# A change to a kernel

A Trainium2 kernel in Tile. Each change is traced through the code before it is run; then its result is given, and at the end why.

## The inputs

From the reference program:

~~~python
D_MODEL = 1024
BATCH = 1
SEQ = 512
DEPTH = 2
CHUNK = 64
EPS = 1e-6
CONV_W = 4
N_BRANCH = 4
BR_WIDTH = D_MODEL // 2
RG_BLOCKS = 8
RG_BLOCK = BR_WIDTH // RG_BLOCKS
RG_C = 8.0
SSD_HEAD_DIM = 64
SSD_HEADS = BR_WIDTH // SSD_HEAD_DIM
SSD_GROUPS = 2
SSD_HPG = SSD_HEADS // SSD_GROUPS
SSD_STATE = 128
SSD_XBC = BR_WIDTH + 2 * SSD_GROUPS * SSD_STATE
ML_HEADS = 4
ML_HEAD_DIM = BR_WIDTH // ML_HEADS
RET_HEADS = 4
RET_QK_DIM = 64
RET_V_DIM = BR_WIDTH // RET_HEADS
ROPE_BASE = 10000.0
IN_WIDTHS = (
    BR_WIDTH, BR_WIDTH,
    SSD_XBC, BR_WIDTH, SSD_HEADS,
    BR_WIDTH, BR_WIDTH, BR_WIDTH, BR_WIDTH, BR_WIDTH,
    ML_HEADS, ML_HEADS,
    RET_HEADS * RET_QK_DIM, RET_HEADS * RET_QK_DIM,
    BR_WIDTH, BR_WIDTH,
    N_BRANCH * D_MODEL,
)
W_IN = sum(IN_WIDTHS)
SPLIT_POINTS = tuple(int(v) for v in np.cumsum(IN_WIDTHS)[:-1])
kernel_name = 'hybrid_rglru_ssd_mlstm_retention_encoder'
_first_inputs = setup_inputs
_narrow_inputs = setup_inputs
~~~

The reference program's inputs, by name, type and shape:

~~~text
x: float32 [1, 512, 1024]
norm_g: float32 [2, 1024]
w_in: float32 [2, 1024, 10768]
a_conv_w: float32 [2, 4, 512]
a_conv_b: float32 [2, 512]
a_gate_a_w: float32 [2, 8, 64, 64]
a_gate_a_b: float32 [2, 512]
a_gate_x_w: float32 [2, 8, 64, 64]
a_gate_x_b: float32 [2, 512]
a_lambda: float32 [2, 512]
b_conv_w: float32 [2, 4, 1024]
b_conv_b: float32 [2, 1024]
b_dt_bias: float32 [2, 8]
b_a_log: float32 [2, 8]
b_d_skip: float32 [2, 8]
b_norm_g: float32 [2, 512]
c_i_bias: float32 [2, 4]
c_f_bias: float32 [2, 4]
c_norm_g: float32 [2, 512]
d_norm_g: float32 [2, 512]
w_branch: float32 [2, 4, 512, 1024]
w_out: float32 [2, 1024, 1024]
final_norm_g: float32 [1024]
~~~

## The kernel

This version passes the check below. Parts that the changes do not touch are left out, as marked.

~~~python
import math
from contextlib import ExitStack
import concourse.bass as bass
import concourse.tile as tile
from concourse import mybir
from concourse._compat import with_exitstack
F32 = mybir.dt.float32
F32R = mybir.dt.float32r
AF = mybir.ActivationFunctionType
ALU = mybir.AluOpType
AX = mybir.AxisListType
L = 2
S = 512
D = 1024
P = 128
NT = S // P
W = 512
EPS = 1e-6
KT = D // P
OFF = {}
_o = 0
for _n, _w in (("ax", 512), ("az", 512), ("xbc", 1024), ("bz", 512), ("dt", 8),
# ... lines 23 to 27 left out
BLOCKS = (
    [("cv", 1)]
    + [("ax", b) for b in range(2)]
    + [("xbc", b) for b in range(4)]
    + [("cq", b) for b in range(2)]
    + [("bz", None)]
    + [("ck", b) for b in range(2)]
    + [("az", b) for b in range(2)]
)
ORDER = (0, 1, 3, 2)
def plan():
    u = []
    def proj(name, b, w=256):
        for h in range(2):
            u.append(("in", OFF[name] + 256 * b, h))
    def proj7(name, b):
        for h in range(2):
            u.append(("in7", OFF[name] + 256 * b, h))
    def merge(n):
        for b in range(4):
            proj7("g", 4 * n + b)
            u.append(("br", n, 256 * b))
    def wide(*names):
        for name in names:
            for q in range(4):
                u.append(("in4", OFF[name], q))
    for name, b in BLOCKS:
        if b is None:
            wide(name)
        else:
            proj(name, b)
    wide("dq", "dv", "co")
    for n in ORDER:
        merge(n)
        if n in (0, 1):
            for b in range(2):
                proj7(("dz", "cz")[n], b)
    for q in range(4):
        u.append(("out4", 0, q))
    for b in range(2, 4):
        for h in range(2):
            u.append(("out", 256 * b, h))
    return u
PLAN = plan()
NU = len(PLAN)
WARM = 14
C_ID, C_TRI, C_MID, C_NEG, C_DE, C_CD, C_KD, C_N = (
    0, 128, 256, 384, 512, 516, 518, 522)
D_DM, D_DS, D_COS, D_SIN, D_N = 0, 512, 768, 1024, 1280
(G_NORM, G_ACW, G_ACB, G_ABA, G_ABX, G_LAM, G_BCW, G_BCB, G_BN, G_CN, G_DN, G_N) = (
    0, 8, 24, 28, 32, 36, 40, 72, 80, 84, 88, 92)
@with_exitstack
def body(ctx, tc, x_in, wu, wz, ag, pp, br, fg, cst, cstd, out, xs, rows):
    nc = tc.nc
    mm, V, A, G = nc.tensor.matmul, nc.vector, nc.scalar, nc.gpsimd
    cp = ctx.enter_context(tc.tile_pool(name="cp", bufs=1))
    lp = ctx.enter_context(tc.tile_pool(name="lp", bufs=1))
    wp = ctx.enter_context(tc.tile_pool(name="wp", bufs=1))
    hp = ctx.enter_context(tc.tile_pool(name="hp", bufs=1))
    sp = ctx.enter_context(tc.tile_pool(name="sp", bufs=1))
    pm = ctx.enter_context(tc.tile_pool(name="pm", bufs=4, space=bass.MemoryType.PSUM))
    px = ctx.enter_context(tc.tile_pool(name="px", bufs=8 - 4, space=bass.MemoryType.PSUM))
    NH = 36
    NTR = 10
    NTM = 5
    uid = [0]
    def nm(s):
        uid[0] += 1
        return f"{s}_{uid[0]}"
    def heap(name, shape=(P, 512), dt=F32):
        return hp.tile(list(shape), dt, name=nm(name), tag="h", bufs=NH)
    def tran(name, shape=(P, 512), dt=F32):
        return hp.tile(list(shape), dt, name=nm(name), tag="t", bufs=NTR)
    def tmain(name, shape=(P, 512), dt=F32):
        return hp.tile(list(shape), dt, name=nm(name), tag="tm", bufs=NTM)
    def small(name, shape, bufs=2):
        return sp.tile(list(shape), F32, name=nm(name), tag=name, bufs=bufs)
    def psm(shape=(P, 512)):
        return pm.tile(list(shape), F32, name=nm("pm"), tag="pm")
    def psx(shape=(P, 512)):
        return px.tile(list(shape), F32, name=nm("px"), tag="px")
    def bc(ap, n):
        return ap.unsqueeze(len(ap.shape)).to_broadcast(list(ap.shape) + [n])
    def bc1(ap, n):
        sh = list(ap.shape)
        return ap.unsqueeze(1).to_broadcast([sh[0], n] + sh[1:])
    c = cp.tile([P, C_N], F32, name="cst_sb")
    ident = c[:, C_ID:C_ID + P]
    tri = c[:, C_TRI:C_TRI + P]
    mid = c[:, C_MID:C_MID + P]
    neg = c[:, C_NEG:C_NEG + P]
    prm = [cp.tile([P, G_N], F32, name=f"pp{l}") for l in range(L)]
    brd = [cp.tile([P, 32], F32, name=f"br{l}") for l in range(L)]
    xt = {}
    def load(dst, src):
        tc.keep_in_program_order(nc.sync.dma_start(dst, src))
    def load_x(src, t, h, q=None):
        xt[t, h] = heap("x")
        tc.keep_in_program_order((q or nc.sync).dma_start(
            xt[t, h], src[t * P:(t + 1) * P, h * 512:(h + 1) * 512]))
    ones = cp.tile([P, P], F32, name="ones")
    mhalf = cp.tile([P, 16], F32, name="mhalf")
    phalf = cp.tile([P, 1], F32, name="phalf")
    ptiny = cp.tile([P, 1], F32, name="ptiny")
    pscale = cp.tile([P, 1], F32, name="pscale")
    cd = cp.tile([P, D_N], F32, name="cstd_sb")
    sD = cp.tile([P, 2, 2, P], F32, name="sD")
    ng0 = cp.tile([P, KT], F32, name="ng0")
    junk1 = cp.tile([P, 1], F32, name="junk1")
    with tc.high_priority():
        load_x(x_in, 0, 0)
        load_x(x_in, 0, 1, nc.scalar)
        tc.keep_in_program_order(nc.scalar.dma_start(ident, cst[:, C_ID:C_ID + P]))
        tc.keep_in_program_order(nc.scalar.dma_start(ng0, pp[0][:, G_NORM:G_NORM + KT]))
        V.memset(ones, 1.0)
        tc.keep_in_program_order(A.activation(junk1, ones[:, 0:1], AF.Square))
        G.memset(mhalf, -0.5)
        warm = psx([P, P])
        for _ in range(WARM):
            mm(warm, ones, ones, start=True, stop=True)
    agw0 = heap("agw")
    def late_loads():
        load(prm[0], pp[0])
        load(c[:, P:], cst[:, P:])
        load(agw0, ag[0])
        load(cd, cstd)
        for l in range(1, L):
            load(prm[l], pp[l])
            load(brd[l], br[l:l + 1, :].to_broadcast([P, 32]))
        G.memset(sD, 0.0)
        G.memset(phalf, 0.5)
        G.memset(ptiny, 1e-17)
        G.memset(pscale, 20.0 * math.log(2.0))
    class Stream:
        def __init__(self):
            self.nxt = 0
            self.ready = {}
            self.raw = []
            self.held = None
        def load(self):
# ... lines 168 to 170 left out
            with tc.high_priority():
                if r < 2:
                    n = 4 * 272
                    src = wz[l, r]
                else:
                    n = 1024
                    src = wu[l * NU + r - 2]
                if i < 2:
                    raw = wp.tile([P, n], F32, name=nm("wr"), tag=("wh", "wl")[i], bufs=4)
                else:
                    raw = wp.tile([P, n], F32, name=nm("wr"), tag="wr", bufs=3)
# ... lines 182 to 194 left out
        def split7(self, i, r0, r1):
            wt = [[wp.tile([P, 2, 4, P], F32R, name=nm(k), tag=k, bufs=4) for k in ("wh", "wl")] for _ in range(3)]
            wt.insert(0, [wp.tile([P, 1, 4, P], F32R, name=nm(k), tag=k, bufs=1) for k in ("wah", "wal")])
            a, b = (r.rearrange("p (i k c) -> p i k c", i=2, k=4) for r in (r0, r1))
            wa, wb, ws_, wt_ = wt
            def high(w, s):
                A.copy(w[0], s)
            def low(w, s):
                V.tensor_tensor(w[1], s, w[0].bitcast(F32), ALU.subtract)
# ... lines 204 to 218 left out
        def split(self, i, raw):
            with tc.high_priority():
                n = raw.shape[1]
                hi = wp.tile([P, n], F32R, name=nm("wh"), tag="wh", bufs=4)
                lo = wp.tile([P, n], F32R, name=nm("wl"), tag="wl", bufs=4)
                h = A.copy(hi, raw)
                if i < 4:
                    fence["A"] = tc.keep_in_program_order(h)
            self.ready[i] = (hi, lo)
            if i >= 5:
                self.low(i, raw)
        def low(self, i, raw):
            with tc.high_priority():
                hi, lo = self.ready[i]
                d = V.tensor_tensor(lo, raw, hi.bitcast(F32), ALU.subtract)
                if i < 4:
                    fence["V"] = tc.keep_in_program_order(d)
        def get(self, i):
            while self.nxt < min(i + 5, L * (NU + 2)):
                self.load()
            return self.ready.pop(i)
    ws = Stream()
    upos = [0]
    def take(n):
        r = [ws.get(upos[0] + j) for j in range(n)]
        upos[0] += n
        return r
    jobs = []
    credit = [0.0]
    def pump(us):
        credit[0] = min(credit[0] + us, 6.0)
        with tc.issue_after(lastpm[0].ins):
            while jobs and credit[0] > 0:
                try:
                    credit[0] -= next(jobs[0][0]) / jobs[0][1]
                except StopIteration:
                    jobs.pop(0)
    lastpm = [None]
    lastact = [None]
    def drain(job):
        while any(j[0] is job for j in jobs):
            for _ in jobs[0][0]:
                pass
            jobs.pop(0)
    def start(job, rate):
        jobs.append((job, rate))
        return job
    def mm3(ps, lh, ll, rh, rl, first, last, **kw):
        mm(ps, lh, rh, start=first, stop=False, **kw)
        mm(ps, lh, rl, start=False, stop=False, **kw)
        lastpm[0] = mm(ps, ll, rh, start=False, stop=last, **kw)
        return lastpm[0]
    def proj_T(acts, consume, nu=2):
# ... lines 272 to 301 left out
        ps = [psm() for _ in range(NT)]
# ... lines 303 to 315 left out
    def split(hi, lo, src, scale):
        A.activation(hi, src, AF.Copy, scale=scale)
        V.scalar_tensor_tensor(lo, src, scale, hi.bitcast(F32), ALU.mult, ALU.subtract)
    def pair(name):
        return heap(name + "h", dt=F32R), heap(name + "l", dt=F32R)
    def rsqrt(dst, src, mul, n):
        V.tensor_scalar(dst, src, mul, EPS, ALU.mult, ALU.add)
        G.tensor_tensor(dst, dst, mhalf[:, :n], ALU.pow)
    def transpose4(src, w=P):
        ps = psx()
        for j in range(4):
            nc.tensor.transpose(ps[:, j * P:(j + 1) * P], src[:, j * P:(j + 1) * P], ident)
        return ps
    def softplus(dst, v, shape):
# ... lines 330 to 344 left out
    def gate2(dst, z):
        A.activation(dst, z, AF.Tanh, scale=0.5)
        V.scalar_tensor_tensor(dst, dst, 1.0, z, ALU.add, ALU.mult)
    ssq = {}
    def square_sum(l, t, col, ap):
        junk = tran("sq")
        A.activation(junk[:, :ap.shape[1]], ap, AF.Square, accum_out=ssq[l][:, t, col:col + 1])
    def partial_sum(l, t):
        v = small("xp", [P, 1], 4)
        V.tensor_reduce(v, ssq[l][:, t, 0:2], AX.X, ALU.add)
        V.tensor_scalar(v, v, 1.0 / D, EPS, ALU.mult, ALU.add)
        return v
    def rstd_of(l, t, part):
        r = small("xr", [P, 1], 4)
        V.tensor_scalar(r, ssq[l][:, t, 2:3], 1.0 / D, part, ALU.mult, ALU.add)
        G.tensor_tensor(r, r, mhalf[:, :1], ALU.pow)
        return r
    def norm_scale(l, t, part):
        r = rstd_of(l, t, part)
        xn = [tmain("xn") for _ in range(2)]
        V.tensor_scalar(xn[0], xt[t, 0], r, None, ALU.mult)
        A.activation(xn[1], xt[t, 1], AF.Copy, scale=r)
        return xn
    def k4(ap):
        return ap.rearrange("p (k s) -> p k s", k=4)
    def norm_turn(l, t, xn, hn):
        for h in range(2):
            ps = transpose4(xn[h])
            o = (slice(None), slice(4 * h, 4 * h + 4), slice(t * P, (t + 1) * P))
            g = prm[l][:, G_NORM + 4 * h:G_NORM + 4 * h + 4]
            V.tensor_tensor(k4(xn[h]), k4(ps), bc(g, P), ALU.mult)
            fence["NA"] = A.copy(hn[0][o], k4(xn[h]))
            fence["N"] = V.tensor_tensor(hn[1][o], k4(xn[h]), hn[0].bitcast(F32)[o], ALU.subtract)
    def head(hn):
# ... lines 379 to 381 left out
        def squares(t):
            for h in range(2):
                junk = tran("sq")
                pin(A.activation(junk, xt[t, h], AF.Square, accum_out=sq_[:, t, 2 * h:2 * h + 1]))
        def factor(t):
            v = small("xp", [P, 1], 4)
            pin(V.tensor_scalar(v, sq_[:, t, 0:1], 1.0 / D, EPS, ALU.mult, ALU.add))
            r[t] = small("xr", [P, 1], 4)
            pin(V.tensor_scalar(r[t], sq_[:, t, 2:3], 1.0 / D, v, ALU.mult, ALU.add))
            pin(G.tensor_tensor(r[t], r[t], mhalf[:, :1], ALU.pow))
        def gains(t, h, ps):
            xn[t, h] = heap("xn") if t < 2 else tmain("xn")
            pin(V.tensor_tensor(k4(xn[t, h]), k4(ps), bc(ng0[:, 4 * h:4 * h + 4], P), ALU.mult))
        def turn0():
            dg = small("dg", [P, P], 1)
            pin(V.tensor_scalar(dg, ident, r[0], None, ALU.mult))
            pss = []
            for h in range(2):
                pss.append(psx())
                for j in range(4):
                    s = slice(j * P, (j + 1) * P)
                    pin(mm(pss[h][:, s], xt[0, h][:, s], dg, start=True, stop=True))
            return pss
        def scaled(t):
            xs_ = []
            for h in range(2):
                xs_.append(tran("xs"))
                if t == 2:
                    pin(V.tensor_scalar(xs_[h], xt[t, h], r[t], None, ALU.mult))
                else:
                    pin(A.activation(xs_[h], xt[t, h], AF.Copy, scale=r[t]))
            return xs_
        def turn(t, xs_):
            pss = []
            for h in range(2):
                pss.append(psx())
                for j in range(4):
                    s = slice(j * P, (j + 1) * P)
                    pin(nc.tensor.transpose(pss[h][:, s], xs_[h][:, s], ident))
            return pss
        def part(t, h, which):
            o = (slice(None), slice(4 * h, 4 * h + 4), slice(t * P, (t + 1) * P))
            if which == 0:
                fence["A"] = pin(A.copy(hn[0][o], k4(xn[t, h])))
            else:
                fence["V"] = pin(V.tensor_tensor(hn[1][o], k4(xn[t, h]), hn[0].bitcast(F32)[o], ALU.subtract))
        first = begin(0)
        use = first[2](0)
        bank = {}
        def plain(t, h):
            if h == 0:
                bank[t] = psm()
            for j in range(4):
                pin(mm(bank[t][:, :272], xn[t, h][:, j * P:(j + 1) * P], ws.raw[h][:, 272 * j:272 * j + 272],
                       start=h == 0 and j == 0, stop=h == 1 and j == 3))
        def three(t):
            ps = psm()[:, :272]
            s = slice(t * P, (t + 1) * P)
            for j in range(8):
                hi, lo = ws.ready[j // 4]
                o = slice((j % 4) * 272, (j % 4) * 272 + 272)
                xh, xl = hn[0][:, j, s], hn[1][:, j, s]
                pin(mm(ps, xh, hi[:, o], start=j == 0, stop=False))
                pin(mm(ps, xh, lo[:, o], start=False, stop=False))
                fence["PE"] = pin(mm(ps, xl, hi[:, o], start=False, stop=j == 7))
            return ps
        ws.load()
# ... lines 449 to 456 left out
        for _ in range(3):
            ws.load()
        late_loads()
        def parts(t):
            for h in range(2):
                part(t, h, 0)
            for h in range(2):
                part(t, h, 1)
# ... lines 465 to 506 left out
        for _ in range(2):
# ... lines 508 to 510 left out
    def new_hn():
        return [hp.tile([P, KT, S], F32R, name=nm("hn"), tag=f"hn{j}", bufs=1) for j in range(2)]
    def load_gates(l):
        t = agw0 if l == 0 else tran("agw")
        if l > 0:
            nc.scalar.dma_start(t, ag[l])
        r = [hp.tile([P, 512], F32R, name=nm("ag"), tag="ag", bufs=2) for _ in range(2)]
        A.copy(r[0], t)
        V.tensor_tensor(r[1], t, r[0].bitcast(F32), ALU.subtract)
        return r
    def conv(ps, p, cw, cb):
        acc = heap("cv")
        A.activation(acc, ps, AF.Identity, scale=p[:, cw + 3:cw + 4], bias=p[:, cb:cb + 1])
        for k in range(1, 4):
            V.scalar_tensor_tensor(acc[:, k:], ps[:, :S - k], p[:, cw + 3 - k:cw + 4 - k],
                                   acc[:, k:], ALU.mult, ALU.add)
        return acc
    def branch_a(l, xcs, agt, ksp, km2):
# ... lines 529 to 571 left out
        for ct in range(4):
            xc, t, q, e = xcs[ct], rs[ct], qs[ct], es[ct]
            d, s = tran("dA"), tran("sA")
            V.tensor_tensor(s, t, q, ALU.mult)
            V.scalar_tensor_tensor(d, t, 1.0, e, ALU.add, ALU.mult)
# ... lines 577 to 588 left out
    def small_gates(l, sm, na):
        a = lp.tile([P, NT, 12], F32, name=nm("a"), tag="a", bufs=1)
        dt_ = lp.tile([P, NT, 12], F32, name=nm("dt"), tag="dt", bufs=1)
# ... lines 592 to 594 left out
        V.tensor_scalar(a[:, :, 8:12], dt_[:, :, 8:12], -1.0, None, ALU.mult)
        ps = psx([P, 3, NT, 12])
        mm(ps[:, 0], tri, a, start=True, stop=True)
        mm(ps[:, 1], ones, a, start=True, stop=True)
        mm(ps[:, 2], mid, a, start=True, stop=True)
        ea = lp.tile([P, 2, NT, 8], F32, name=nm("ea"), tag="ea", bufs=1)
        A.activation(ea, ps[:, 0:2, :, 0:8], AF.Exp)
        fcs = lp.tile([P, 2, NT, 4], F32, name=nm("fcs"), tag="fcs", bufs=1)
        V.tensor_copy(fcs, ps[:, 0:2, :, 8:12])
        am = lp.tile([P, NT, 12], F32, name=nm("am"), tag="am", bufs=1)
        V.tensor_copy(am[:, :, 0:8], ps[:, 2, :, 0:8])
        V.tensor_tensor(am[:, :, 8:12], sm[:, :, 12:16], ps[:, 2, :, 8:12], ALU.subtract)
        psf, psi = psx([4, 512]), psx([4, 512])
        for t in range(NT):
            s = slice(t * P, (t + 1) * P)
            nc.tensor.transpose(psf[:, s], a[:, t, 8:12], ident)
            nc.tensor.transpose(psi[:, s], sm[:, t, 12:16], ident)
        fT = tran("fT", [4, 512])
        A.copy(fT, psf)
        mT = heap("mT", [4, 512])
        V.tensor_tensor_scan(mT, fT, psi, 0.0, ALU.add, ALU.max)
        psB, psC = psx([8, 512]), psx([4, 512])
        for t in range(NT):
            s = slice(t * P, (t + 1) * P)
            mm(psB[:, s], a[:, t, 0:8], mid, start=True, stop=True)
            mm(psC[:, s], a[:, t, 8:12], mid, start=True, stop=True)
        rB, rC = tran("rB", [8, 512]), tran("rC", [4, 512])
        A.copy(rB, psB)
        nc.sync.dma_start(rows[l, 0:8], rB)
# ... lines 624 to 627 left out
        V.tensor_tensor(mk, mTv[:, :, P - 1:P].to_broadcast([4, NT, 4]),
                        bc1(c[0:4, C_KD:C_KD + 4], NT), ALU.mult)
        ps = psx([P, 2, NT, 4])
        mm(ps[:, 0], ones[0:4, :], mk, start=True, stop=True)
        for t in range(NT):
            nc.tensor.transpose(ps[:, 1, t, :], mT[:, t * P:(t + 1) * P], ident[0:4, 0:4])
        mend = small("mend", [P, NT + 1, 4])
        V.memset(mend[:, 0, :], 0.0)
# ... lines 636 to 638 left out
        em = lp.tile([P, NT, 4], F32, name=nm("em"), tag="em", bufs=1)
# ... lines 640 to 645 left out
        A.activation(fcs, fcs, AF.Exp)
        return a, dt_, ea, fcs, am, em
    def parameters(l):
        p, b = prm[l], brd[l]
        agt = load_gates(l)
        half = lp.tile([P, 52], F32, name=nm("half"), tag="half", bufs=1)
        V.tensor_scalar(half[:, 0:40], p[:, G_BCW:G_BCW + 40], 0.5, None, ALU.mult)
        V.tensor_scalar(half[:, 40:44], p[:, G_BN:G_BN + 4], 0.5, None, ALU.mult)
        V.tensor_scalar(half[:, 44:48], p[:, G_CN:G_CN + 4], 0.25, None, ALU.mult)
        V.tensor_scalar(half[:, 48:52], p[:, G_DN:G_DN + 4], 0.5, None, ALU.mult)
        ksp = lp.tile([P, 4], F32, name=nm("ksp"), tag="ksp", bufs=1)
        nl = small("nl", [P, 4])
        V.tensor_scalar(nl, p[:, G_LAM:G_LAM + 4], -1.0, None, ALU.mult)
        softplus(ksp, nl, [P, 4])
        km2 = lp.tile([P, 4], F32, name=nm("km2"), tag="km2", bufs=1)
        V.tensor_scalar(km2, ksp, -8.0, None, ALU.mult)
        V.tensor_scalar(ksp, ksp, 4.0, None, ALU.mult)
        na = lp.tile([P, 8], F32, name=nm("na"), tag="na", bufs=1)
# ... lines 664 to 668 left out
    def behind(e):
        return tc.issue_after(fence[e].ins)
    def begin(l):
        b = brd[l]
        sm = lp.tile([P, NT, 16], F32, name=nm("sm"), tag="sm", bufs=1)
# ... lines 674 to 677 left out
        def use_v(blk):
            def f(t, ps):
                if blk == 0:
                    d = V.tensor_tensor(sm[:, t, :], ps[:, 256:272], b[:, 0:16], ALU.add)
                h = A.copy(v1[t][:, 2 * blk:2 * blk + 2, 0:128],
                           ps[:, 0:256].rearrange("p (h d) -> p h d", d=P))
                if l == 0 and blk == 0:
                    pin(d), pin(h)
                elif blk == 0:
                    fence["V"], fence["A"] = d, h
            return f
        return sm, v1, use_v
    def layer(l, hn, hn2, first=None):
        p, b = prm[l], brd[l]
        if l == 0:
            sm, v1, use_v = first
            with behind("A"), behind("V"), behind("PE"):
                ws.split(4, ws.raw[4])
                ws.low(4, ws.raw[4])
                proj_N(hn, use_v(1), order=(2, 3, 0, 1))
        else:
            sm, v1, use_v = begin(l)
            proj_N(hn, use_v(0), 272, mid=lambda t: norm_turn(*turn.pop(0)) if turn else None)
            with behind("N"), behind("NA"):
                for i_, raw in ws.held:
# ... lines 703 to 708 left out
        for blk in range(2):
            def use_ax(ct, ps, blk=blk):
                k = 2 * blk + ct
                xcs[k] = conv(ps, p, G_ACW + 4 * k, G_ACB + k)
            last = proj_T(hn, use_ax)
            if blk == 0:
                with tc.issue_after(last.ins):
                    a, dt_, ea, fcs, am, em = small_gates(l, sm, na)
        jA = start(branch_a(l, xcs, agt, ksp, km2), 0.3)
        hA = xcs
        xbc = [None] * 8
        for blk in range(4):
            def use_xbc(ct, ps, blk=blk):
                k = 2 * blk + ct
                acc = conv(ps, half, 4 * k, 32 + k)
                t = tmain("th")
                A.activation(t, acc, AF.Tanh)
                V.scalar_tensor_tensor(acc, t, 1.0, acc, ALU.add, ALU.mult)
                xbc[k] = acc
            proj_T(hn, use_xbc)
        qT, kT = [None] * 4, [None] * 4
        for blk in range(2):
            def use_q(ct, ps, blk=blk):
                k = 2 * blk + ct
                qT[k] = heap("qT")
                A.copy(qT[k], ps)
            proj_T(hn, use_q)
        zB = [heap("zB") for _ in range(NT)]
        proj_W(hn, lambda t, ps: gate2(zB[t], ps))
        yB, xB = [None] * 4, []
        hC = []
        mixC = branch_c(l, qT, kT, v1, am, fcs, em, hC)
        start(branch_b(l, b, xbc, zB, am, dt_, ea, xB, lambda: next(mixC)), 1.1)
        def finish_b():
            for j in range(4):
                yB[j] = heap("yB")
                A.activation(yB[j], turn_all(xB, j), AF.Copy, scale=half[:, 40 + j:41 + j])
                yield 1.2
        for blk in range(2):
            def use_k(ct, ps, blk=blk):
                k = 2 * blk + ct
                kT[k] = heap("kT")
                A.activation(kT[k], ps, AF.Copy, scale=float(P) ** -0.5)
# ... lines 752 to 755 left out
            def use_az(ct, ps, blk=blk):
                k = 2 * blk + ct
                z = heap("yA")
                gate2(z, ps)
                V.scalar_tensor_tensor(z, z, 0.5, hA[k], ALU.mult, ALU.mult)
                yA[k] = z
            proj_T(hn, use_az)
        bq = {}
        def quarter(r, s):
            return [[hn2[j][:, 4 * r + k, 256 * s:256 * s + 256] for k in range(4)] for j in range(2)]
        t3 = []
        def combine():
            B = [[(slice(None), slice(4 * r, 4 * r + 4), slice(256 * s, 256 * s + 256)) for s in range(2)]
# ... lines 769 to 771 left out
            for kk in range(2):
# ... lines 773 to 783 left out
                t3.append(f[0, 1])
                for n_, d, new in (("T1", (0, 0), tran), ("T2", (1, 1), tran), ("T4", (1, 0), heap)):
                    h, q = (new(n_, [P, 2, 256], F32R) for _ in range(2))
                    A.copy(h, f[d])
# ... lines 788 to 792 left out
        def in_place():
            with tc.high_priority():
                for kk in range(2):
                    o = (slice(None), slice(2 * kk, 2 * kk + 2), slice(256, 512))
                    A.copy(hn2[0][o], t3[kk])
                    V.tensor_tensor(hn2[1][o], t3[kk], hn2[0].bitcast(F32)[o], ALU.subtract)
            bq["T3"] = quarter(0, 1)
# ... lines 800 to 803 left out
        def use_qk(t, ps):
            r = heap("qk", [P, 8, 2, 32])
            u, v = tmain("ropeu", [P, 8, 2, 32]), tmain("ropev", [P, 8, 2, 32])
            for w, f in ((u, cos), (v, sin)):
                V.tensor_tensor(w.rearrange("p (j h) e i -> p j (h e) i", j=2),
                                ps.rearrange("p (j h i) -> p j h i", j=2, i=32),
                                f[:, :, t, :].unsqueeze(2).to_broadcast([P, 2, 8, 32]), ALU.mult)
            V.tensor_tensor(r[:, :, 0, :], u[:, :, 0, :], v[:, :, 1, :], ALU.subtract)
            V.tensor_tensor(r[:, :, 1, :], v[:, :, 0, :], u[:, :, 1, :], ALU.add)
            qk[t] = r
# ... lines 814 to 820 left out
        def halves(y):
            r = []
            for k in range(4):
                h, q = pair("y")
                A.copy(h, y[k])
                V.tensor_tensor(q, y[k], h.bitcast(F32), ALU.subtract)
                r.append((h, q))
            return r
        steps = combine()
        bq.update(B11=quarter(0, 0), B21=quarter(1, 0), B22=quarter(1, 1))
        def use_o(t, ps):
            g = tmain("to")
            A.activation(g, ps, AF.Tanh, scale=0.5)
            V.scalar_tensor_tensor(hC[t], g, 1.0, hC[t], ALU.add, ALU.mult)
        for _ in steps:
# ... lines 836 to 838 left out
        def turn_all(y, j):
            ps = psx()
            for t in range(NT):
                nc.tensor.transpose(ps[:, t * P:(t + 1) * P], y[t][:, j * P:(j + 1) * P], ident)
            return ps
        def finish_cd(y, z, mul, gcol):
# ... lines 845 to 882 left out
                def up(ct, th=th):
                    if ct == 0:
                        th.append(take(1)[0])
                    u = th[2]
                    ps = psm()
                    for j in range(4):
                        o = j * 256 + ct * P
                        mm3(ps, u[0][:, o:o + P], u[1][:, o:o + P], yT[j][0], yT[j][1], j == 0, j == 3)
                    return ps
                def first(up=up, th=th):
                    th.append(up(0))
                    pump(2.6)
                def upper(q, th=th, use_up=use_up):
                    A.activation(th[0], th[0], AF.Tanh, scale=0.5)
                    use_up(0, th[3])
                def lower(q, X, th=th):
                    A.activation(q[:, 0], X, AF.Tanh, scale=0.5)
                    A.activation(q[:, 1], q[:, 1], AF.Tanh, scale=0.5)
                def rest(up=up, use_up=use_up):
                    p1 = up(1)
                    with tc.high_priority():
                        use_up(1, p1)
                    pump(2.6)
# ... lines 906 to 908 left out
        def seven(th, tail, first, upper, lower):
# ... lines 910 to 913 left out
            X = psx([P, 256])
            def product(ps, a, b, first):
                for k in range(4):
                    mm3(ps, w[a][0][:, k], w[a][1][:, k], bq[b][0][k], bq[b][1][k],
                        first and k == 0, k == 3, skip_group_check=True)
                pump(1.3)
            def last():
                product(Y[0], "A12", "B21", True)
                with tc.high_priority():
                    V.tensor_tensor(q[0][:, 0], q[0][:, 0], Y[0], ALU.add)
            Y = [psm([P, 256]) for _ in range(2)]
            product(X, "A11", "B11", True)
            with tc.high_priority():
                A.copy(q[0][:, 0], X)
            if tail:
                tail()
            else:
                last()
            product(X, "S2", "T2", False)
            with tc.high_priority():
                lastact[0] = A.copy(q[0][:, 1], X)
            if tail:
                last()
            product(Y[1], "S1", "T1", True)
            with tc.high_priority():
                lastact[0] = A.copy(q[1][:, 1], Y[1])
# ... lines 940 to 950 left out
                lower(q[1], X)
        def gate7(name, tail):
            zs = []
            for blk in range(2):
                th = [heap(name) for _ in range(2)]
                zs += th
                def gate(z):
                    g = tmain("tz")
                    A.activation(g, z, AF.Tanh, scale=0.5)
                    V.scalar_tensor_tensor(z, g, 1.0, z, ALU.add, ALU.mult)
                def lower(q, X, th=th):
                    A.copy(q[:, 0], X)
                    gate(th[1])
                seven(th, tail, None, lambda q, th=th: gate(th[0]), lower)
                tail = None
            return zs
        drain(jB)
        in_place()
        zD = gate7("zD", merge(0, yTA))
        jG = start(finish_cd(yDr, zD, 1.0 / P, 48), 0.3)
        zC = gate7("zC", merge(1, halves(yB)))
        drain(jG)
        jF = start(finish_cd(hC, zC, 0.25 / P, 44), 0.4)
        merge(3, halves(zD))()
        drain(jF)
        merge(2, halves(zC))()
        src = x_in if l == 0 else xs
        for t in range(NT):
            for h in range(2):
                load_x(src, t, h)
        return mp
    def head_squares(y, ss):
        sq = tran("sq", [P, P])
        for h in range(4):
            A.activation(sq, y[:, h * P:(h + 1) * P], AF.Square, accum_out=ss[:, h:h + 1])
    def head_scale(y, r):
        for h in range(4):
            s = slice(h * P, (h + 1) * P)
            A.activation(y[:, s], y[:, s], AF.Copy, scale=r[:, h:h + 1])
    def spread(l, h):
        r = tran("row", [P, NT, P])
        nc.sync.dma_start(r.rearrange("p t l -> p (t l)"), rows[l, h:h + 1, :].to_broadcast([P, 512]))
        return r
    def branch_b(l, b, xbc, zB, am, dt_, ea, ys, ahead):
        BT, CT = xbc[4:6], xbc[6:8]
        xd, xdt, Bt = [], [], []
        for t in range(NT):
            s = slice(t * P, (t + 1) * P)
            ps = psx()
            for j in range(4):
                nc.tensor.transpose(ps[:, j * P:(j + 1) * P], xbc[j][:, s], ident)
            v = ps.rearrange("p (h d) -> p h d", d=64)
            xdt.append(heap("xdt"))
            V.tensor_tensor(xdt[t].rearrange("p (h d) -> p h d", d=64), v, bc(dt_[:, t, 0:8], 64), ALU.mult)
            xd.append(heap("xd"))
            V.tensor_tensor(xd[t].rearrange("p (h d) -> p h d", d=64), v, bc(b[:, 24:32], 64), ALU.mult)
            if t % 2:
                yield 2.6
        for q in range(2):
            ps = psx()
            for j in range(4):
                t, g = 2 * q + j // 2, j % 2
                nc.tensor.transpose(ps[:, j * P:(j + 1) * P], BT[g][:, t * P:(t + 1) * P], ident)
            Bt.append(heap("Bt"))
            A.copy(Bt[q], ps)
        for g in range(2):
            ps = psx()
            for t in range(NT):
                s = slice(t * P, (t + 1) * P)
                mm(ps[:, s], BT[g][:, s], CT[g][:, s], start=True, stop=True)
            cbm = tran("cbm", [P, NT, P])
            V.tensor_tensor(cbm, ps.rearrange("p (t l) -> p t l", l=P), bc1(tri, NT), ALU.mult)
            M = []
            dend = small("dend", [P, NT, 4])
            row = spread(l, 4 * g)
            for e in range(4):
                h = 4 * g + e
                E = heap("E", [P, NT, P])
                for t in range(NT):
                    V.tensor_scalar(E[:, t], row[:, t], am[:, t, h:h + 1], 0.0, ALU.subtract, ALU.min)
                if e < 3:
                    row = spread(l, h + 1)
                A.activation(E, E, AF.Exp)
                V.tensor_copy(dend[:, :, e], E[:, :, P - 1])
                V.tensor_tensor(E, E, cbm, ALU.mult)
                M.append(E)
                yield 1.4
            cs = slice(256 * g, 256 * g + 256)
            hd = lambda v: v.rearrange("p (h d) -> p h d", d=64)
            two = lambda v, t: v[t // 2][:, t % 2]
            xe = [tran("xe", [P, 2, 256]) for _ in range(2)]
            st = [tran("stB", [P, 2, 256]) for _ in range(2)]
            pst = [psx([P, 2, 256]) for _ in range(2)]
            for t in range(NT - 1):
                V.tensor_tensor(hd(two(xe, t)), hd(xdt[t][:, cs]), bc(dend[:, t, :], 64), ALU.mult)
            for t in range(NT - 1):
                o = (t % 2) * 256 + g * P
                mm(two(pst, t), Bt[t // 2][:, o:o + P], two(xe, t), start=True, stop=True)
            py = [psx([P, 2, 256]) for _ in range(2)]
            for t in range(NT):
                for e in reversed(range(4)):
                    o = 256 * g + 64 * e
                    mm(two(py, t)[:, 64 * e:64 * e + 64], M[e][:, t, :], xdt[t][:, o:o + 64], start=True, stop=True)
            yield 3.0
            V.tensor_copy(two(st, 0), two(pst, 0))
            for t in range(1, NT - 1):
                V.tensor_tensor(hd(two(st, t)), hd(two(st, t - 1)),
                                bc(ea[:, 1, t, 4 * g:4 * g + 4], 64), ALU.mult)
                V.tensor_tensor(two(st, t), two(st, t), two(pst, t), ALU.add)
            for t in range(NT):
                V.tensor_tensor(xd[t][:, cs], xd[t][:, cs], two(py, t), ALU.add)
            yield 1.5
            po = [psx([P, 2, 256]) for _ in range(2)]
            for t in range(1, NT):
                s = slice(t * P, (t + 1) * P)
                mm(two(po, t - 1), CT[g][:, s], two(st, t - 1), start=True, stop=True)
            for t in range(1, NT):
                yo = tran("yo", [P, 256])
                V.tensor_tensor(hd(yo), hd(two(po, t - 1)), bc(ea[:, 0, t, 4 * g:4 * g + 4], 64), ALU.mult)
                V.tensor_tensor(xd[t][:, cs], xd[t][:, cs], yo, ALU.add)
            yield 1.5
        ahead()
        ss = small("bs", [P, NT])
        for t in range(NT):
            V.tensor_tensor(xd[t], xd[t], zB[t], ALU.mult)
            sq = tran("sq")
            A.activation(sq, xd[t], AF.Square, accum_out=ss[:, t:t + 1])
            if t == 1:
                yield 4.0
        r = small("brr", [P, NT])
        rsqrt(r, ss, 0.25 / W, NT)
        yield 4.0
        for t in range(NT):
            V.tensor_scalar(xd[t], xd[t], r[:, t:t + 1], None, ALU.mult)
        yield 2.0
        ys.extend(xd)
    def branch_c(l, qT, kT, v1, am, fcs, em, hC):
        Ps, Ks = [], []
        def decay(h, row):
            E = tran("EC", [P, NT, P])
            for t in range(NT):
                V.scalar_tensor_tensor(E[:, t], row[:, t], am[:, t, 8 + h:9 + h], neg, ALU.add, ALU.add)
            A.activation(E, E, AF.Exp)
            return E
        Es = [decay(0, spread(l, 8))]
        row = spread(l, 9)
        yield 2.0
        for h in range(4):
            E = Es[h]
            ps = psx([P, NT, P])
            for t in range(NT):
                s = slice(t * P, (t + 1) * P)
                mm(ps[:, t], kT[h][:, s], qT[h][:, s], start=True, stop=True)
            Pm = heap("PC", [P, NT, P])
            V.tensor_tensor(Pm, ps, E, ALU.mult)
            Ps.append(Pm)
            ps = psx([P, NT, P])
            for t in range(NT - 1):
                nc.tensor.transpose(ps[:, t], kT[h][:, t * P:(t + 1) * P], ident)
            ke = heap("ke", [P, NT - 1, P])
            V.tensor_tensor(ke, ps[:, 0:NT - 1], E[:, 0:NT - 1, P - 1:P].to_broadcast([P, NT - 1, P]), ALU.mult)
            Ks.append(ke)
            if h < 3:
                Es.append(decay(h + 1, row))
            if h < 2:
                row = spread(l, 10 + h)
            yield 2.6
        st = None
        for t in range(NT):
            s = slice(t * P, (t + 1) * P)
            num = tran("num", [P, 4, 129])
            for j in range(2):
                hs = slice(2 * j, 2 * j + 2)
                pi = psx([P, 2, 129])
                for i in range(2):
                    h = 2 * j + i
                    mm(pi[:, i], Ps[h][:, t], v1[t][:, h], start=True, stop=True)
                if t == 0:
                    A.copy(num[:, hs], pi)
                    continue
                pq = psx([P, 2, 129])
                for i in range(2):
                    h = 2 * j + i
                    mm(pq[:, i], qT[h][:, s], st[:, h], start=True, stop=True)
                V.tensor_tensor(num[:, hs], pq, bc(fcs[:, 0, t, hs], 129), ALU.mult)
                V.tensor_tensor(num[:, hs], num[:, hs], pi, ALU.add)
            if t < NT - 1:
                new = tran("stC", [P, 4, 129])
                for j in range(2):
                    pc = psx([P, 2, 129])
                    for i in range(2):
                        h = 2 * j + i
                        mm(pc[:, i], Ks[h][:, t], v1[t][:, h], start=True, stop=True)
                    if t == 0:
                        V.tensor_copy(new[:, 2 * j:2 * j + 2], pc)
                    else:
                        for i in range(2):
                            h = 2 * j + i
# ... lines 1149 to 1157 left out
            h_ = heap("hC")
            V.tensor_tensor(h_.rearrange("p (h d) -> p h d", d=P), num[:, :, 0:128], bc(dn, P), ALU.mult)
            hC.append(h_)
            yield 1.0
    def branch_d(qk, vD, ys):
# ... lines 1163 to 1165 left out
        for t in range(NT):
            s = slice(t * P, (t + 1) * P)
            ps = psx()
            for j in range(4):
                src = qk[t].rearrange("p h e i -> p (h e i)")
                nc.tensor.transpose(ps[:, j * P:(j + 1) * P], src[:, j * P:(j + 1) * P], ident)
            for j in range(2):
                A.copy(qT[j][:, s], ps[:, j * P:(j + 1) * P])
                A.copy(kT[j][:, s], ps[:, (2 + j) * P:(3 + j) * P])
            if t < NT - 1:
                kv = qk[t][:, 4:8].rearrange("p h e i -> p h (e i)")
                V.tensor_tensor(kv, kv, bc(c[:, C_DE:C_DE + 4], 64), ALU.mult)
            kd.append(qk[t][:, 4:8])
            yield 1.0
# ... lines 1180 to 1186 left out
        for g in range(2):
            ps = [psx([P, NT, P]) for _ in range(2)]
            for t in range(NT):
                s = slice(t * P, (t + 1) * P)
                for i in range(2):
                    r = slice(64 * i, 64 * i + 64)
                    mm(ps[i][:, t], kT[g][r, s], qT[g][r, s], start=True, stop=True)
            for i in range(2):
                h = 2 * g + i
# ... lines 1196 to 1199 left out
        for t in range(NT):
            s = slice(t * P, (t + 1) * P)
            ps = psx([P, 4, P])
            for h in range(4):
                mm(ps[:, h], In[h][:, t], vD[t][:, h * P:(h + 1) * P], start=h == 0, stop=t == 0 and h == 3)
            if t > 0:
                for g in range(2):
                    mm(ps[:, 2 * g:2 * g + 2], qs[g][:, s], sD[:, g].rearrange("p i d -> p (i d)"),
                       start=False, stop=g == 1)
            if t < NT - 1:
                pst = psx([P, 2, P])
                kv = kd[t].rearrange("p h e i -> p h (e i)")
                for h in range(4):
                    r = slice(64 * (h % 2), 64 * (h % 2) + 64)
                    mm(pst[r, h // 2], kv[:, h], vD[t][:, h * P:(h + 1) * P], start=True, stop=True)
                for i in range(2):
                    r = slice(64 * i, 64 * i + 64)
                    if t == 0:
                        V.tensor_copy(sD[r, :, i], pst[r])
                    else:
                        for g in range(2):
                            V.scalar_tensor_tensor(sD[r, g, i], sD[r, g, i], c[r, C_CD + g:C_CD + g + 1],
# ... lines 1222 to 1226 left out
    ssq[0] = cp.tile([P, NT, 3], F32, name="ssq0")
# ... lines 1228 to 1231 left out
    for l in range(L):
        mp = layer(l, hn, hn2, first)
        ssq[l + 1] = cp.tile([P, NT, 3], F32, name=f"ssq{l + 1}")
# ... lines 1235 to 1237 left out
        else:
            fgt = []
            for h in range(2):
                fgt.append(hp.tile([P, 512], F32, name=nm("fgt"), tag="ag", bufs=2))
                nc.scalar.dma_start(fgt[h], fg[:, h * 512:(h + 1) * 512].to_broadcast([P, 512]))
        xo, xo1, parts = {}, {}, {}
        def use_out0(t, ps):
            V.tensor_tensor(xt[t, 0], xt[t, 0], ps, ALU.add)
            square_sum(l + 1, t, 0, xt[t, 0])
            if l + 1 == L:
                xo[t] = heap("xo")
                V.tensor_tensor(xo[t], xt[t, 0], fgt[0], ALU.mult)
        proj_W(mp, use_out0)
        for blk in range(1, 3):
            def use_out(t, ps, blk=blk):
# ... lines 1253 to 1263 left out
                if l + 1 < L:
                    for h in range(2):
                        nc.scalar.dma_start(xs[t * P:(t + 1) * P, h * 512:(h + 1) * 512], xt[t, h])
                    turn.append((l + 1, t, norm_scale(l + 1, t, parts[t]), hn2))
                else:
                    r = rstd_of(l + 1, t, parts[t])
                    A.activation(xo[t], xo[t], AF.Copy, scale=r)
# ... lines 1271 to 1274 left out
            if blk == 2 and l + 1 < L:
                ws.held = []
            proj_N(mp, use_out, mid=lambda t: norm_turn(*turn.pop(0)) if len(turn) > 1 else None)
def _constants(np):
    i = np.arange(P, dtype=np.float64)
    s, t = i[:, None], i[None, :]
    c = np.zeros((P, C_N))
    d = np.zeros((P, D_N))
    c[:, C_ID:C_ID + P] = np.eye(P)
    c[:, C_TRI:C_TRI + P] = s <= t
    c[:, C_MID:C_MID + P] = np.where(s < P // 2, -1.0 * (s > t), s <= t)
    c[:, C_NEG:C_NEG + P] = np.where(s <= t, 0.0, -1e30)
    lg = np.log1p(-np.exp2(-5.0 - np.arange(4)))
    for h in range(4):
        d[:, D_DM + h * P:D_DM + (h + 1) * P] = np.where(t >= s, np.exp(lg[h] * np.maximum(t - s, 0)), 0.0)
        c[:, C_DE + h] = np.exp(lg[h] * (P - 1 - i))
        r = slice(64 * (h % 2), 64 * (h % 2) + 64)
        o = D_DS + (h // 2) * P
        d[r, o:o + P] = np.exp(lg[h] * (t + 1))
        c[r, C_CD + h // 2] = np.exp(lg[h] * P)
        c[h, C_KD + h] = 1.0
    f4 = np.float32
    inv = f4(10000.0) ** (-np.arange(32, dtype=f4) / f4(32))
    ang = (np.arange(S, dtype=f4)[:, None] * inv.astype(f4)).astype(np.float64)
    for j, m in ((0, 1.0), (1, 0.125)):
        for o, f in ((D_COS, np.cos), (D_SIN, np.sin)):
            d[:, o + 128 * j:o + 128 * j + 128] = (m * f(ang)).reshape(NT, P, 32).transpose(1, 0, 2).reshape(P, 128)
    return c.astype(np.float32), d.astype(np.float32)
def kernel(**inputs):
    import numpy as np
    import concourse.bacc as bacc
    from concourse.bass_utils import run_bass_kernel_spmd
    I = {k: np.asarray(v) for k, v in inputs.items()}
    w_in, w_br, w_out = I["w_in"], I["w_branch"], I["w_out"]
    def tile_k(m):
        return m.reshape(-1, P, m.shape[1]).transpose(1, 0, 2).reshape(P, -1)
    wu = np.empty((L * NU, P, 1024), np.float32)
    wz = np.empty((L, 2, P, 4 * 272), np.float32)
    for l in range(L):
        for i, u in enumerate(PLAN):
            if u[0] == "in7":
                m = w_in[l, 512 * u[2]:512 * u[2] + 512, u[1]:u[1] + 256]
                wu[l * NU + i] = m.reshape(4, P, 2, P).transpose(1, 2, 0, 3).reshape(P, 1024)
                continue
            if u[0] == "in":
                m = w_in[l, 512 * u[2]:512 * u[2] + 512, u[1]:u[1] + 256]
            elif u[0] == "in4":
                m = w_in[l, 256 * u[2]:256 * u[2] + 256, u[1]:u[1] + 512]
            elif u[0] == "out4":
                m = w_out[l, 256 * u[2]:256 * u[2] + 256, u[1]:u[1] + 512]
            elif u[0] == "br":
                m = w_br[l, u[1], :, u[2]:u[2] + 256]
            else:
                m = w_out[l, 512 * u[2]:512 * u[2] + 512, u[1]:u[1] + 256]
            wu[l * NU + i] = tile_k(m)
        for h in range(2):
            rows = w_in[l, 512 * h:512 * h + 512]
            m = np.concatenate([rows[:, OFF["cv"]:OFF["cv"] + 256], rows[:, OFF["dt"]:OFF["dt"] + 8],
                                rows[:, OFF["cf"]:OFF["cf"] + 4], rows[:, OFF["ci"]:OFF["ci"] + 4]], axis=1)
            wz[l, h] = tile_k(m)
    ag = np.zeros((L, P, 4, P), np.float32)
    ga, gx = I["a_gate_a_w"], I["a_gate_x_w"]
    for ct in range(4):
        ag[:, 0:64, ct, 0:64] = ga[:, 2 * ct]
        ag[:, 0:64, ct, 64:P] = gx[:, 2 * ct]
        ag[:, 64:P, ct, 0:64] = gx[:, 2 * ct + 1]
        ag[:, 64:P, ct, 64:P] = ga[:, 2 * ct + 1]
    ag = ag.reshape(L, P, 512)
    def cols(v):
        return v.reshape(L, -1, P).transpose(0, 2, 1)
    def swapped(v):
        return np.roll(cols(v), 64, axis=1)
    def taps(v):
        return v.reshape(L, 4, -1, P).transpose(0, 3, 2, 1).reshape(L, P, -1)
    pp = np.concatenate([cols(I["norm_g"]), taps(I["a_conv_w"]), cols(I["a_conv_b"]), cols(I["a_gate_a_b"]),
                         swapped(I["a_gate_x_b"]), cols(I["a_lambda"]), taps(I["b_conv_w"]), cols(I["b_conv_b"]),
                         cols(I["b_norm_g"]), cols(I["c_norm_g"]), cols(I["d_norm_g"])], axis=2)
    br = np.concatenate([I["b_dt_bias"], I["c_f_bias"], I["c_i_bias"], I["b_a_log"], I["b_d_skip"]], axis=1)
    arrays = {
        "x": I["x"].reshape(S, D), "wu": wu, "wz": wz, "ag": ag, "pp": pp, "br": br,
        "fg": I["final_norm_g"].reshape(1, D),
    }
    arrays["cst"], arrays["cstd"] = _constants(np)
    arrays = {k: np.ascontiguousarray(v) for k, v in arrays.items()}
    nc = bacc.Bacc("TRN2", target_bir_lowering=False, num_devices=1)
    args = [nc.dram_tensor(f"in_{k}_dram", v.shape, mybir.dt.from_np(v.dtype), kind="ExternalInput").ap()
            for k, v in arrays.items()]
    o = nc.dram_tensor("out_0_dram", (S, D), F32, kind="ExternalOutput").ap()
    with tile.TileContext(nc) as tc:
        with tc.tile_pool(name="dram", bufs=1, space=bass.MemoryType.DRAM) as dp:
            xs = dp.tile([S, D], F32, name="xs")
            rows = dp.tile([L, 12, S], F32, name="rows")
            body(tc, *args, o, xs, rows)
    r = run_bass_kernel_spmd(nc, [{f"in_{k}_dram": v for k, v in arrays.items()}], core_ids=[0])
    return r.results[0]["out_0_dram"].reshape(1, S, D)
~~~

## The check

Each version is built for the chip and then run in the instruction-level simulator with its race detector on. The run must end, and the outputs must be finite and agree with the reference within bounds. A version can fail by a data race, a semaphore race, a deadlock, NaN or inf, wrong values, a read of memory that it has not written, or a refusal by the build. The simulator fills memory that was never written with NaN and refuses most reads of bytes that still belong to an earlier tile. Tile gives a tile its slot at its first write; tiles of one tag take their slots in the order in which the code first writes them, while other ready work may be reordered; a deadlock over slots is found when the kernel is built. The race detector takes semaphore waits and drains, with what follows from them, as order. Queue order serves between TensorE's matmuls and transposes, except in the row-tile case below; on another engine it does not order a compute instruction's write after an earlier compute instruction's read, whatever the distance. It also counts as data races, when nothing orders them, two engines on one PSUM bank and 32-partition quadrant, reads included; two matmuls from different row tiles of one tiling mode into one bank and quadrant; and two Pool instructions in which different Q7 cores both read or both write the same 16 partitions, the cores being counted from each operand's start partition. A wait on an engine's compute instruction covers its earlier compute instructions. Most reads of SBUF or PSUM bytes last written under another tensor's name are refused, padding included.

## Change 1, to the kernel above

~~~diff
--- before.py
+++ after.py
@@ -74,8 +74,8 @@
 C_ID, C_TRI, C_MID, C_NEG, C_DE, C_CD, C_KD, C_N = (
     0, 128, 256, 384, 512, 516, 518, 522)
 D_DM, D_DS, D_COS, D_SIN, D_N = 0, 512, 768, 1024, 1280
-(G_NORM, G_ACW, G_ACB, G_ABA, G_ABX, G_LAM, G_BCW, G_BCB, G_BN, G_CN, G_DN, G_N) = (
-    0, 8, 24, 28, 32, 36, 40, 72, 80, 84, 88, 92)
+(G_NORM, G_ACW, G_ACB, G_ABA, G_ABX, G_LAM, G_BCW, G_BCB, G_BN, G_CN, G_DN, G_BD, G_N) = (
+    0, 8, 24, 28, 32, 36, 40, 72, 80, 84, 88, 92, 96)
 @with_exitstack
 def body(ctx, tc, x_in, wu, wz, ag, pp, br, fg, cst, cstd, out, xs, rows):
     nc = tc.nc
@@ -993,7 +993,7 @@
         return r
     def branch_b(l, b, xbc, zB, am, dt_, ea, ys, ahead):
         BT, CT = xbc[4:6], xbc[6:8]
-        xd, xdt, Bt = [], [], []
+        xd, xdt, Bt = zB, [], []
         for t in range(NT):
             s = slice(t * P, (t + 1) * P)
             ps = psx()
@@ -1002,8 +1002,6 @@
             v = ps.rearrange("p (h d) -> p h d", d=64)
             xdt.append(heap("xdt"))
             V.tensor_tensor(xdt[t].rearrange("p (h d) -> p h d", d=64), v, bc(dt_[:, t, 0:8], 64), ALU.mult)
-            xd.append(heap("xd"))
-            V.tensor_tensor(xd[t].rearrange("p (h d) -> p h d", d=64), v, bc(b[:, 24:32], 64), ALU.mult)
             if t % 2:
                 yield 2.6
         for q in range(2):
@@ -1046,33 +1044,42 @@
             for t in range(NT - 1):
                 o = (t % 2) * 256 + g * P
                 mm(two(pst, t), Bt[t // 2][:, o:o + P], two(xe, t), start=True, stop=True)
-            py = [psx([P, 2, 256]) for _ in range(2)]
-            for t in range(NT):
-                for e in reversed(range(4)):
-                    o = 256 * g + 64 * e
-                    mm(two(py, t)[:, 64 * e:64 * e + 64], M[e][:, t, :], xdt[t][:, o:o + 64], start=True, stop=True)
+            py = [psx() for _ in range(2)]
+            for j in range(2):
+                for t in range(NT):
+                    for i in range(2):
+                        o = 256 * g + 128 * j + 64 * i
+                        mm(py[j][64 * i:64 * i + 64, t * P:(t + 1) * P], xdt[t][:, o:o + 64], M[2 * j + i][:, t, :],
+                           start=True, stop=True)
             yield 3.0
+            for j in range(2):
+                x = xbc[2 * g + j]
+                V.scalar_tensor_tensor(x, x, prm[l][:, G_BD + 2 * g + j:G_BD + 2 * g + j + 1], py[j],
+                                       ALU.mult, ALU.add)
             V.tensor_copy(two(st, 0), two(pst, 0))
             for t in range(1, NT - 1):
                 V.tensor_tensor(hd(two(st, t)), hd(two(st, t - 1)),
                                 bc(ea[:, 1, t, 4 * g:4 * g + 4], 64), ALU.mult)
                 V.tensor_tensor(two(st, t), two(st, t), two(pst, t), ALU.add)
-            for t in range(NT):
-                V.tensor_tensor(xd[t][:, cs], xd[t][:, cs], two(py, t), ALU.add)
             yield 1.5
             po = [psx([P, 2, 256]) for _ in range(2)]
             for t in range(1, NT):
                 s = slice(t * P, (t + 1) * P)
                 mm(two(po, t - 1), CT[g][:, s], two(st, t - 1), start=True, stop=True)
+            pt = [psx([P, 2, 256]) for _ in range(2)]
+            for t in range(NT):
+                for j in range(2):
+                    nc.tensor.transpose(two(pt, t)[:, j * P:(j + 1) * P], xbc[2 * g + j][:, t * P:(t + 1) * P], ident)
+            V.tensor_tensor(zB[0][:, cs], zB[0][:, cs], two(pt, 0), ALU.mult)
             for t in range(1, NT):
                 yo = tran("yo", [P, 256])
                 V.tensor_tensor(hd(yo), hd(two(po, t - 1)), bc(ea[:, 0, t, 4 * g:4 * g + 4], 64), ALU.mult)
-                V.tensor_tensor(xd[t][:, cs], xd[t][:, cs], yo, ALU.add)
+                V.tensor_tensor(yo, yo, two(pt, t), ALU.add)
+                V.tensor_tensor(zB[t][:, cs], zB[t][:, cs], yo, ALU.mult)
             yield 1.5
         ahead()
         ss = small("bs", [P, NT])
         for t in range(NT):
-            V.tensor_tensor(xd[t], xd[t], zB[t], ALU.mult)
             sq = tran("sq")
             A.activation(sq, xd[t], AF.Square, accum_out=ss[:, t:t + 1])
             if t == 1:
@@ -1348,7 +1355,8 @@
         return v.reshape(L, 4, -1, P).transpose(0, 3, 2, 1).reshape(L, P, -1)
     pp = np.concatenate([cols(I["norm_g"]), taps(I["a_conv_w"]), cols(I["a_conv_b"]), cols(I["a_gate_a_b"]),
                          swapped(I["a_gate_x_b"]), cols(I["a_lambda"]), taps(I["b_conv_w"]), cols(I["b_conv_b"]),
-                         cols(I["b_norm_g"]), cols(I["c_norm_g"]), cols(I["d_norm_g"])], axis=2)
+                         cols(I["b_norm_g"]), cols(I["c_norm_g"]), cols(I["d_norm_g"]),
+                         cols(np.repeat(I["b_d_skip"], 64, axis=1))], axis=2)
     br = np.concatenate([I["b_dt_bias"], I["c_f_bias"], I["c_i_bias"], I["b_a_log"], I["b_d_skip"]], axis=1)
     arrays = {
         "x": I["x"].reshape(S, D), "wu": wu, "wz": wz, "ag": ag, "pp": pp, "br": br,
~~~

### Trace

1. The hunks in order.
 - Constants: `G_BD` = 92 and `G_N` = 96; each `prm[l]` tile in `cp` becomes [128, 96].
 - `branch_b` start: `xd` becomes the list `zB`; the four `heap("xd")` tiles (tag "h") and the skip product from `b[:, 24:32]` go.
 - Middle: `py` becomes two [128, 512] banks (tag "px"), channels on partitions; a new in-place update of `xbc[2g+j]`; the adds into `xd` go; new `pt` (two banks, tag "px") takes transposes back to time on partitions; `yo` takes `pt` and multiplies `zB[t][:, cs]`.
 - Tail: the product `xd[t] * zB[t]` goes.
 - Host: `pp` gets `cols(np.repeat(b_d_skip, 64, axis=1))`.

2. Host layout. Does the width of `pp` agree with the tile? The pieces up to `d_norm_g` end at 92. The new piece is [L, 512] reshaped to (L, 4, 128) and transposed to (L, 128, 4), which gives 96. `load(prm[0], pp[0])` and the later `load(prm[l], pp[l])` fill all 96 columns before `branch_b`. `np.repeat` on axis 1 gives channel 64h+d the skip of head h; column 2g+j, partition p is channel 128(2g+j)+p. `G_BD + 2g + j` reaches 95 at most. Older offsets do not move. The data grows by 16 bytes per partition in each of two tiles, from 368 to 384, and with SBUF padded to 32 bytes both already took 384, so no space sum is needed.

3. New `py` matmuls. The old form was `mm(out, M[e][:, t, :], xdt...)`, giving out[l, d] = sum over s of M[s, l]·xdt[s, d]. The new one has lhsT = `xdt[t][:, o:o + 64]` ([128, 64]) and rhs = `M[2 * j + i][:, t, :]` ([128, 128]), so out[d, l], shape [64, 128], the same sum transposed. Heads: o = 256g+128j+64i is head 4g+2j+i; `M` was appended for h = 4g+e, so e = 2j+i. First trip (g=0, j=0, t=0, i=0): partitions 0–63, columns 0–127, head 0. Middle (g=0, j=1, t=2, i=1): partitions 64–127, columns 256–383, o=192, head 3. Last (g=1, j=1, t=3, i=1): partitions 64–127, columns 384–511, o=448, head 7. All 128×512 elements of each `py[j]` are written once.

4. Is the half-height output legal, and does `start=True` damage neighbours? Output partitions start at 0 or 64, which the Trainium skill's TensorE page allows as column tiles. K is 128 in every one, so there is one row tile, and the rule about different row tiles in one bank is not touched. Each `start` clears written-bits over the bank in its quadrants, not data; no group stays open, each matmul being start and stop together. Earlier columns keep their values.

5. The vector update `scalar_tensor_tensor(x, x, prm[...], py[j], mult, add)`. Operands: `x` in SBUF [128, 512] fp32, a [128, 1] scalar in SBUF, and `py[j]` as the only PSUM tensor input; VectorE may take one. All start at partition 0, so no quadrant mismatch arises. Written before read? `xbc[k]` comes from `use_xbc`; `py[j]` is complete by step 3. Does anything later still want the unmodified x? The transposes into `xdt` read `xbc[0..3]` at the head of the generator, and Tile tracks the write after that read. `BT` and `CT` are `xbc[4:6]` and `xbc[6:8]`; indices 2g+j stay in 0..3, each updated once (0, 1 in g=0; 2, 3 in g=1). The result is skip·x plus the in-chunk sum.

6. `pt`. `two(pt, t)` is `pt[t // 2][:, t % 2]`, [128, 256]. For t=0, j=0 it gets columns 0–127 from `xbc[2g]`; for t=3, j=1 columns 128–255 of the second half of `pt[1]`. Channel order is 256g+128j+p, matching `cs`. `ident` is [128, 128] fp32 as in the sibling transposes. The sources were written by VectorE, and Tile inserts that wait.

7. Combination. For t=0 there is no carried state: `zB[0][:, cs]` times `pt`. For t=1 and 3: `yo` = po·ea, plus `pt`, then into `zB`. The old value was (D·x + py + yo)·zB; the new one is the same sum. Each vector instruction has at most one PSUM input (`po` with `ea`; `yo` with `pt`; `zB` with `pt`). With g=0 covering columns 0–255 and g=1 covering 256–511, all of `zB[t]` is multiplied once before Square reads it. Removing the later product avoids a second gate.

8. Is `zB` written before use, and is the alias harmless? `proj_W(hn, lambda t, ps: gate2(zB[t], ps))` precedes `start(branch_b(...))`. The body of `proj_W` is left out; the old code read `zB` at the generator's tail and the new code reads it somewhat earlier, but still after that call is traced, so Tile records the dependency. `ys.extend(xd)` hands over the four `zB` tiles, which `turn_all(xB, j)` reads; `zB` has no other reader in the printed lines.

9. PSUM slots. Tag "px" has four banks. Per g, after the `ps` read into `cbm`, the first writes run pst0, pst1, py0, py1, po0, po1, pt0, pt1. Could `po` and `pt` together lock? `pst` is freed by the `st` copies and adds, `py` by the two updates; neither needs a later px tile. `po` needs `st` and `pt` needs the updates, and the instructions that make those are the readers of `pst` and `py`; where no slot is free yet, `po` or `pt` waits for these readers. So all four slots turn over. Were one slot held elsewhere, `pt1` could take `po0` after the `yo` writes for t=1 and t=2, which need no `pt`; two `yo` tiles fit in ten "t" slots. No `po` or `pt` survives a yield. No cycle.

10. Heap slots. Before, after the first loop: four `xdt`, four `xd`, four `zB`, with `xbc[0..3]` released. Now `xbc[0..3]` stay instead of `xd`: the same twelve. During that loop the old code briefly held more. `xbc[0..1]` go after g=0's transposes and `xbc[2..3]` after g=1's; at the tail only `zB` remains where `xd` did. Pressure on tag "h" is never higher. Lifetime of `yo` grows by one vector instruction.

11. Names: `l` is a parameter of `branch_b`, and `prm` is in the enclosing scope; `b` is merely unused. Races: every new access goes through Tile tiles, so waits are generated; the removed adds carried no wait needed elsewhere.

12. No fault was found. The riskiest new access is the in-place rewrite of `xbc[2g+j]`, closed by the `xdt` transposes being the only earlier readers and by `BT, CT = xbc[4:6], xbc[6:8]`. The second risk, four px banks for `po` and `pt`, is closed by step 9. The forecast is that the version passes; residual doubt lies in scheduling of the left-out neighbours.

Verdict before the run: it passes the check (chance of passing: 89 in 100).

### Result

The version passed the check. It also gave the right result on a Trainium2 chip.

## Why change 1 passed

A near version deadlocked:

~~~text
DeadlockException: Deadlock detected!
Tile E_341_1849 (needed by I-1850, InstTensorScalarPtr from kernel.py::1028) is waiting for a slot of tag 'h' of pool 'hp' (bufs=36); all of that tag's slots are held by Bt_296_1646, Bt_298_1653, E_337_1829, E_339_1839, cv_108_608, cv_138_737, cv_140_767, cv_148_809, cv_157_854, cv_176_933, cv_179_966, cv_219_1176, kT_276_1543, kT_278_1572, kT_294_1639, kT_311_1728, qT_230_1231, qT_232_1263, qT_240_1304, qT_244_1337, v1_10_127, v1_11_129, v1_8_123, v1_9_125, xd_322_1772, xd_323_1774, xd_324_1776, xdt_280_1579, xdt_282_1586, xdt_284_1593, xdt_286_1600, yA_332_1815, zB_245_1346, zB_246_1347, zB_ [cut]
[cut]
~~~

From that version to this one:

~~~diff
--- before.py
+++ after.py
@@ -994,5 +994,5 @@
     def branch_b(l, b, xbc, zB, am, dt_, ea, ys, ahead):
         BT, CT = xbc[4:6], xbc[6:8]
-        xd, xdt, Bt = [None], [], []
+        xd, xdt, Bt = zB, [], []
         for t in range(NT):
             s = slice(t * P, (t + 1) * P)
@@ -1067,21 +1067,18 @@
                 s = slice(t * P, (t + 1) * P)
                 mm(two(po, t - 1), CT[g][:, s], two(st, t - 1), start=True, stop=True)
+            pt = [psx([P, 2, 256]) for _ in range(2)]
+            for t in range(NT):
+                for j in range(2):
+                    nc.tensor.transpose(two(pt, t)[:, j * P:(j + 1) * P], xbc[2 * g + j][:, t * P:(t + 1) * P], ident)
+            V.tensor_tensor(zB[0][:, cs], zB[0][:, cs], two(pt, 0), ALU.mult)
             for t in range(1, NT):
-                if g == 0:
-                    xd.append(heap("xd"))
-                V.tensor_tensor(hd(xd[t][:, cs]), hd(two(po, t - 1)), bc(ea[:, 0, t, 4 * g:4 * g + 4], 64), ALU.mult)
+                yo = tran("yo", [P, 256])
+                V.tensor_tensor(hd(yo), hd(two(po, t - 1)), bc(ea[:, 0, t, 4 * g:4 * g + 4], 64), ALU.mult)
+                V.tensor_tensor(yo, yo, two(pt, t), ALU.add)
+                V.tensor_tensor(zB[t][:, cs], zB[t][:, cs], yo, ALU.mult)
             yield 1.5
         ahead()
         ss = small("bs", [P, NT])
         for t in range(NT):
-            ps = psx()
-            for j in range(4):
-                nc.tensor.transpose(ps[:, j * P:(j + 1) * P], xbc[j][:, t * P:(t + 1) * P], ident)
-            if t == 0:
-                xd[0] = heap("xd")
-                V.tensor_tensor(xd[0], ps, zB[0], ALU.mult)
-            else:
-                V.tensor_tensor(xd[t], xd[t], ps, ALU.add)
-                V.tensor_tensor(xd[t], xd[t], zB[t], ALU.mult)
             sq = tran("sq")
             A.activation(sq, xd[t], AF.Square, accum_out=ss[:, t:t + 1])
~~~

The easiest break was tag "h", `bufs=36`. The change keeps `xbc[0..3]` alive past the first loop, because they collect the skip and in-chunk sums, so something else must go. `xd, xdt, Bt = zB, [], []` removes it: the output is built in `zB` and no `heap("xd")` is made. By count from the code, after the first loop the old kernel held 4 `xdt` + 4 `xd` + 4 `zB` = 12; the new one holds 4 `xdt` + 4 `zB` + 4 `xbc`, also 12, and 10 once the g=0 transposes into `pt` have read `xbc[0..1]`.

The near version made `xd` in g=0 and transposed `xbc` only at the tail. In g=1 that is 4 `xdt` + 4 `zB` + 4 `xbc` + 3 `xd` = 15. Its message fits: `E_341_1849` has no slot while `xd_322_1772`, `xd_323_1774` and `xd_324_1776` hold three, with `E_337_1829` and `E_339_1839` already placed. The `xbc`, `zB` and `xd` readers stand after that `E` in the same generator and depend on it, so it waits on itself. Which listed `cv` tiles are `xbc` is likely, not named.

The deciding rule, that a tile needs a free slot of its tag at its first write, comes from the check's terms and the message. The near version was stopped at build; this one was also right on a chip.

The trace in hindsight. The forecast was right. Step 10 decided it: it weighed `xbc[0..3]` kept against `xd` dropped, counted twelve against twelve, and noted that `xbc[0..1]` are released after g=0's transposes. That is exactly where the near version ran out. Step 9's order for the four px banks and step 3's head and column numbers (o=192 for head 3, o=448 for head 7) also recount correctly.

Step 8 rested on the left-out body of `proj_W`, and the last step left doubt over the scheduling of unprinted neighbours; the pass settles both for this kernel.

To carry over. When a change keeps input tiles alive longer in a pool with a fixed slot count, count the live tiles of that tag at each later first write, and where no slot is free, check that whatever frees them does not depend on that write.
